# A change to a kernel

A Trainium2 kernel in raw Bass. Each change is traced through the code before it is run; then its result is given, and at the end why.

## The inputs

From the reference program:

~~~python
D_MODEL = 1024
BATCH = 1
SEQ = 256
DEPTH = 1
N_META = 16
ATTN_HEADS = 4
ATTN_HEAD_DIM = 64
ATTN_VALUE_DIM = 2 * ATTN_HEAD_DIM
ATTN_WIDTH = ATTN_HEADS * ATTN_VALUE_DIM
CONV_WIDTH = D_MODEL - ATTN_WIDTH
CONV_K = 3
MIX_WIDTH = ATTN_WIDTH + CONV_WIDTH
IN_PROJ_WIDTH = 3 * ATTN_WIDTH + 3 * CONV_WIDTH
N_EXPERTS = 16
EC_CAPACITY_FACTOR = 2
D_FF_EXPERT = 2 * D_MODEL
ROPE_THETA = 10000.0
Q_BLOCK = 128
NORM_EPS = 1e-6
N_BRANCHES = 4
BRANCH_WIDTH = 512
D_FF = 4 * D_MODEL
DN_HEADS = 4
DN_HEAD_DIM = 128
DN_CONV = 4
DN_CHUNK = 64
MLA_HEADS = 4
MLA_Q_RANK = 256
MLA_KV_RANK = 128
MLA_NOPE = 128
MLA_ROPE = 64
MLA_V = 128
MLA_QK_DIM = MLA_NOPE + MLA_ROPE
SG_GROUPS = 4
SG_GROUP_DIM = 128
SG_CHUNK = 128
FOX_HEADS = 4
FOX_HEAD_DIM = 128
D_IN = sum(IN_SPLITS)
_drawn_inputs = setup_inputs
def setup_inputs(seed=0):
    out = dict(first_inputs(seed))
    for name, value in second_inputs(seed + 1).items():
        if name != "x":
            out[name + "_2"] = value
    return out
def setup_inputs(seed=0):
    import zlib
    import numpy as np
    out = dict(_drawn_inputs(seed))
    spreads = {}
    factors = {'lambda_q1': 8.0,
     'attn_subln_g': 3.729,
     'ffn_norm_g': 3.964,
     'mla_q_norm_g_2': 6.351,
     'mla_kv_norm_g_2': 3.432,
     'mla_qk_q_g_2': 6.075,
     'mla_qk_k_g_2': 6.016,
     'fox_q_norm_g_2': 4.181,
     'fox_k_norm_g_2': 4.613,
     'dn_out_norm_g_2': 3.466,
     'sg_v_norm_g_2': 4.938,
     'sg_b_s_2': 3.411}
    for name, (base, spread) in spreads.items():
        noise = np.random.default_rng([zlib.crc32(name.encode()), seed]).standard_normal(out[name].shape)
        drawn = base * np.exp(spread * noise) if base else spread * noise
        out[name] = __import__('jax').numpy.asarray(drawn.astype(out[name].dtype))
    for name, factor in factors.items():
        out[name] = (out[name] * factor).astype(out[name].dtype)
    return out
~~~

## The kernel

This version passes the check below. Parts that the changes do not touch are left out, as marked.

~~~python
from contextlib import ExitStack
from itertools import cycle
import numpy as np
import concourse.bass as bass
from concourse import mybir
F32 = mybir.dt.float32
F32R = mybir.dt.float32r
I32 = mybir.dt.int32
ALU = mybir.AluOpType
ACT = mybir.ActivationFunctionType
AX = mybir.AxisListType.X
P = 128
D = 1024
L = 272
NM = 16
NE = 16
CAP = 34
EPS = 1e-6
TT = [(16, 128), (144, 128), (0, 16)]
# ... lines 20 to 23 left out
K_TRIC, K_TRI, K_ONE, K_BLK, K_SEL, K_LEV, K_MB, K_INV = 0, 128, 256, 384, 512, 768, 1536, 1792
# ... lines 25 to 45 left out
GATHERED = ((0, 3), (3, 16))
# ... lines 47 to 81 left out
class Signals:
    def __init__(self, new):
        self.new, self.sems, self.count, self.value, self.final = new, {}, {}, {}, False
    def begin(self):
        self.count = dict.fromkeys(self.count, 0)
# ... lines 87 to 91 left out
    def mark(self, name, *event, by=1):
        self.count[name] = self.count.get(name, 0) + by
        if not self.final:
            assert event not in self.value, event
        self.value[event] = (name, self.count[name])
        return self.sem(name), by
    def at(self, *event):
        if not self.final:
            return None, 0
        name, n = self.value[event]
        return self.sem(name), n
    def now(self, name):
        return self.sem(name), self.count.get(name, 0)
# ... lines 105 to 107 left out
    def wait_ge(self, sem, value):
        if sem is not None and self.reached.get(sem.name, 0) < value:
            self.e.wait_ge(sem, value)
            self.reached[sem.name] = value
class Rehearsal:
    def then_inc(self, sem, by):
        return self
    def take(self, *args, **kw):
        return self
    matmul = transpose = activation = copy = mul = tensor_tensor = tensor_scalar = take
    scalar_tensor_tensor = tensor_reduce = tensor_copy = reciprocal = memset = max = match_replace = take
    tensor_tensor_scan = dma_start = take
    def wait_ge(self, sem, value):
        return self
class Banks:
# ... lines 123 to 126 left out
    def put(self, bank, *tile):
        before, self.held[bank] = self.held.get(bank), tile
        self.where[tile] = bank
        return before
    def of(self, *tile):
        return self.where.get(tile, 0)
# ... lines 133 to 137 left out
class Memory:
    def __init__(self, nc):
# ... lines 140 to 143 left out
        self.cst = cst = sb("cst", 0, NCST)
# ... lines 145 to 154 left out
        self.ident = cst[:, C_ID:C_ID + 128]
        self.ones = cst[:, C_ONE:C_ONE + 128]
        self.cosT = cst[:, C_COS:C_COS + L]
        self.sinT = cst[:, C_SIN:C_SIN + L]
        self.rotm = cst[:, C_ROT:C_ROT + 128]
        self.iota = cst[:, C_IOTA:C_IOTA + 64]
        self.wr = vec[:, V_WR:V_WR + 128].rearrange("p (k c) -> p k c", k=8)
# ... lines 162 to 170 left out
        self.ang, self.kk, self.rr = small(64), small(64), small(64)
        self.lt, self.l2, self.l3, self.lam = small(128), small(2), small(2), small(2)
        self.st = small(16)
        self.oss, self.osr = small(12), small(12)
        self.rt, self.m8 = small(12), small(8)
        self.fr = small(16)
        self.spx, self.spa = small2(8), small2(8)
        self.g8, self.lf, self.beta = small2(4), small2(4), small2(4)
        self.ea = small(4)
        self.GC, self.eg, self.ed, self.egl, self.bg = small(40), small(8), small(8), small(16), small(8)
        self.n8 = [small(8), small(8)]
        self.c4 = {key: small(4) for key in [(name, ti) for name in ("fq", "fk", "sg", "q", "k", "on") for ti in range(2)]}
        self.c1 = {key: small(1) for key in [(name, ti) for name in ("cq", "ckv", "kr") for ti in range(2)]}
        self.sr = small(12)
        self.g1 = small(8)
        ring0 = 6440
        self.ring_four = [sb(f"ring{s}", ring0 + 8192 * s, 8192) for s in range(RING // 4)]
        self.ring = [self.ring_four[s // 4][:, 2048 * (s % 4):2048 * (s % 4) + 2048] for s in range(RING)]
        at = [ring0]
        def take(name, n, *dims):
            v = sb(name, at[0], n)
            at[0] += -(-n // 8) * 8
            if len(dims) == 1:
                v = v.rearrange("p (a b) -> p a b", a=dims[0])
            elif len(dims) == 2:
                v = v.rearrange("p (a b c) -> p a b c", a=dims[0], b=dims[1])
            return v
        at[0] = ring0 + 2048 * (WH_SLOT + 2)
        self.kT = take("kT", 4 * L, 4)
        self.qT = take("qT", 4 * L, 4)
        self.Am, self.AT = take("Am", 2 * L, 2), take("AT", 2 * 3 * 128, 2, 3)
        self.cv = take("cv", 2 * L, 2)
        self.Pm, self.up = take("Pm", 4 * L, 2, 2), take("up", 2 * (L + 2), 2)
        self.Osq = take("Osq", 512)
        self.O = take("O", 3 * 512, 3)
        mix0 = at[0]
        self.mixT = take("mixT", 8 * L, 8)
        hnlo = sb("hnlo", at[0], 8 * L, F32R).rearrange("p (a b) -> p a b", a=8)
        ar0 = ring0 + 2048 * RING
        assert at[0] + 8 * L <= ar0
        at[0] = mix0
        self.qraw, self.t1, self.t2 = take("qraw", 2 * L, 2), take("t1", 2 * L, 2), take("t2", 2 * L, 2)
# ... lines 213 to 218 stand in the diff
        self.hnp = [sb("hnhi", at[0], 8 * L, F32R).rearrange("p (a b) -> p a b", a=8), hnlo]
        at[0] += 8 * L
        self.cxs = take("cxs", L)
        self.ring_lo = [sb(f"ringlo{s}", ring0 + 2048 * s, 2048, F32R) for s in range(IN_SLOTS)]
        self.wh = [sb(f"wh{j}", ring0 + 2048 * WH_SLOT + 1024 * j, 1024, F32R) for j in range(4)] + [sb("wh4", junk0, 1024, F32R)]
        self.aT = self.gbc[:, 0:L + 6]
        self.wk = self.gbc[:, 280:280 + 2 * (L + 6)].rearrange("p (a b) -> p a b", a=2)
        at[0] = ar0
        self.XG = take("XG", 8 * 576, 8)
        self.S = sb("S", at[0], 2 * NE * CAP, F32R).rearrange("p (a b c) -> p a b c", a=2, b=NE)
        at[0] += 2 * NE * CAP
        self.GA, self.GT = take("GA", 256, 2), take("GT", 256, 2)
        at[0] = ar0 + 6272
        xn0 = at[0]
        self.Y = take("Y", 1024)
        at[0] += 1024
        self.SL = self.gbc.rearrange("p (q c) -> p q c", q=2)
        self.HT = take("HT", 1024, 8)
        self.HT0 = self.XG[:, :, 416:544]
        self.lg, self.af, self.ps = take("lg", 48, 3), take("af", 48, 3), take("ps", 48, 3)
        assert at[0] <= nc_top
        hi = sb("XNhi", xn0, 2048, F32R).rearrange("p (t c) -> p t c", t=2)
        lo = [sb("XNlo0", xn0 + 2048, 1024, F32R), sb("XNlo1", hx + 2048, 1024, F32R)]
        self.XNp = [[hi[:, ti, :] for ti in range(2)], lo]
        at[0] = ring0
        hr = sb("hr", at[0], 4096, F32R).rearrange("p (q c) -> p q c", q=2)
        self.hT = [hr[:, q, :].rearrange("p (k c) -> p k c", k=8) for q in range(2)]
        self.hT2 = hr.rearrange("p q (k c) -> p k q c", k=8)
        self.BH = hr.rearrange("p q (j c) -> p q j c", j=2)
        late0 = at[0] = ring0 + 4096
        self.R1, self.R4 = take("R1", 4096), take("R4", 4096)
        self.NN = NN = take("NN", 3072)
        self.KG = take("KG", 1024, 2, 4)
        raw0 = at[0]
        assert raw0 == ring0 + 2048 * RAW_SLOT
        self.raw = [sb(f"raw{r}", raw0 + 1024 * r, 1024) for r in range(RAW)]
        at[0] = raw0 + 1024 * RAW
        KW = take("KW", NK2 + NW2)
        self.KW, self.KT, self.VW = KW, KW[:, 0:NK2], KW[:, NK2:NK2 + NW2]
        at[0] = ring0 + 2048 * WP_SLOT
        wp = sb("wp", at[0], WR * 2048, F32R).rearrange("p (w q c) -> p w q c", w=WR, q=2)
        self.wp_hi, self.wp_lo = [wp[:, w, 0, :] for w in range(WR)], [wp[:, w, 1, :] for w in range(WR)]
# ... lines 261 to 321 left out
        at[0] = big0
# ... lines 323 to 329 left out
        at[0] = big0 + 16384 + 4 * 256
# ... lines 331 to 345 left out
        at = (0, 2048, 2048, 0)[i] + m * 256
# ... lines 347 to 361 left out
def pe_program(pe, m, sig, banks):
    e, at, mark = pe.e, sig.at, sig.mark
    PS, ident = m.PS, m.ident
    def room(bank, *tile):
        before = banks.put(bank, *tile)
        if before is not None:
            pe.wait_ge(*at("out", *before))
        return bank
    def idle_run(n, bank, a, b):
        for _ in range(n):
            e.matmul(PS[:, bank, 0:b.shape[1]], a, b, start=True, stop=True)
    pe.wait_ge(*at("zeros"))
    idle_run(13, 7, m.ZD[:, 0:128], m.ZD)
    pe.wait_ge(*at("ident"))
    for ti, (c0, n) in enumerate(TT):
        for half in range(2):
            b = room(2 * ti + half, "hnT1", ti, half)
            pe.wait_ge(*at("xn1", ti))
            for k in range(4):
                c = half * 4 + k
                ins = e.transpose(PS[:, b, k * 128:k * 128 + n], m.XN[0:n, ti, c * 128:c * 128 + 128], ident[0:n, 0:n])
# ... lines 383 to 387 left out
    def proj(tile, bank, j):
        b = room(bank, *tile)
# ... lines 390 to 396 left out
        for ti in range(3):
# ... lines 398 to 407 left out
    def meta_values():
        c0, n = TT[2]
# ... lines 410 to 412 left out
        for k in range(2):
            for g in range(4):
                o = (2 * (g % 2) + k) * 512
                ins = e.matmul(PS[32 * g:32 * g + n, b, :], m.hnT[:, 2 * g + k, c0:c0 + n],
                               m.ring[4 + g // 2][:, o:o + 512], start=(k == 0), stop=(k == 1), tile_position=(0, 32 * g))
        ins.then_inc(*mark("pe_proj", "in", "V", 2))
    def value_piece(p):
        hi, lo = first(8 + p)
        for ti, (c0, n) in enumerate(TT[:2]):
            b = room(6 + ti, "V", ti) if p == 0 else 6 + ti
            for k2 in range(2):
                k = 2 * p + k2
                for q, w in ((0, hi), (1, hi), (0, lo)):
                    ins = e.matmul(PS[:, b, :], m.hnp[q][:, k, c0:c0 + n], w[:, k2, :],
# ... lines 427 to 431 left out
    idle_run(4, 7, ident, m.cst[:, 0:256])
    for ti in range(3):
# ... lines 434 to 441 left out
    def scores(u):
        ti, h = divmod(u, 4)
# ... lines 444 to 453 left out
        c0, n = TT[ti]
        for i in range(2):
# ... lines 456 to 460 left out
            e.matmul(PS[0:n, b, 0:L], m.qT[rows, h, c0:c0 + n], m.kT[rows, h, :], start=True, stop=True).then_inc(*mark("pe_attn", "in", "s", u, i))
    def turn_probs(u):
# ... lines 463 to 465 left out
        for kt, (k0, kn) in enumerate(TT):
            ins = e.transpose(PS[0:kn, b, kt * 128:kt * 128 + n], m.Am[0:n, u % 2, k0:k0 + kn], ident[0:n, 0:n])
        ins.then_inc(*mark("pe_attn", "in", "AT", u))
    def values(u):
        ti, h = divmod(u, 4)
        n = TT[ti][1]
# ... lines 472 to 475 left out
        if ti == 2:
            for kt, (k0, kn) in enumerate(TT):
# ... lines 478 to 482 left out
        for kt, (k0, kn) in enumerate(TT):
# ... lines 484 to 486 left out
    def turn_out(ti):
        c0, n = TT[ti]
        b = room(5 if ti < 2 else 4, "oT", ti)
        pe.wait_ge(*at("o normed", ti))
        if ti == 2:
            e.transpose(PS[:, b, 0:128], m.O[:, 2, 0:128], ident).then_inc(*mark("pe_attn", "in", "oT", 2))
            return
        for h in range(4):
            ins = e.transpose(PS[:, b, h * 128:h * 128 + n], m.O[0:n, ti, h * 128:h * 128 + 128], ident[0:n, 0:n])
# ... lines 496 to 512 left out
            turn_out(0)
    conv(9)
    turn_probs(8)
    conv(10)
    values(8)
    conv(11)
    def out_tile(ti, db, bank):
        c0, n = TT[ti]
        b = room(bank, "wo", ti, db)
        pe.wait_ge(*at("out", "oT", ti))
        for c in range(8):
            if c > 3:
                pe.wait_ge(*at("out", "conv", 3 * (c - 4) + 2))
            pe.wait_ge(*at("w", 12 + c // 2))
            w = m.ring[ring_slot(12 + c // 2)]
            o = (c % 2) * 1024 + db * 512
            ins = e.matmul(PS[0:n, b, :], m.mixT[:, c, c0:c0 + n], w[:, o:o + 512], start=(c == 0), stop=(c == 7))
        ins.then_inc(*mark("pe_out", "in", "wo", ti, db))
    def turn_rows(ti, b0, b1):
        c0, n = TT[ti]
        for half in range(2):
            b = room((b0, b1)[half], "hnT2", ti, half)
            pe.wait_ge(*(at("out", "wo", ti, half) if ti < 2 else at("meta rows")))
            for k in range(4):
                c = half * 4 + k
                ins = e.transpose(PS[:, b, k * 128:k * 128 + n], m.H[0:n, ti, c * 128:c * 128 + 128], ident[0:n, 0:n])
            ins.then_inc(*mark("pe_out", "in", "hnT2", ti, half))
    out_tile(0, 0, 0)
    turn_out(1)
    out_tile(0, 1, 1)
    turn_out(2)
    c0, n = TT[2]
    b = room(5, "wo2")
    pe.wait_ge(*at("out", "oT", 2))
    for c in range(4):
        for g in range(4):
            ch, db = 4 * (g % 2) + c, g // 2
            w = m.ring[ring_slot(12 + ch // 2)]
            o = (ch % 2) * 1024 + db * 512
            ins = e.matmul(PS[32 * g:32 * g + n, b, :], m.mixT[:, ch, c0:c0 + n], w[:, o:o + 512], start=(c == 0), stop=(c == 3),
                           tile_position=(0, 32 * g))
    ins.then_inc(*mark("pe_out", "in", "wo2"))
    turn_rows(0, 6, 7)
# ... lines 556 to 581 stand in the diff
    misc = cycle((5, 6, 7))
    def gather(c, part):
        e0, e1 = GATHERED[part]
        b = room(4 + 2 * part + c % 2, "xg", c, part)
        for ti in range(2):
            pe.wait_ge(*at("xn hi", ti))
            pe.wait_ge(*at("xn lo", ti))
            pe.wait_ge(*at("slots", part))
            for q in range(2):
                ins = e.matmul(PS[:, b, 0:CAP * (e1 - e0)], m.XNp[q][ti][:, c * 128:c * 128 + 128], m.S[:, ti, e0:e1, :],
                               start=(ti == 0 and q == 0), stop=(ti == 1 and q == 1))
        ins.then_inc(*mark("pe_moe", "in", "xg", c, part))
    def gate_up(ex):
        r0 = CAP * ex
        for k in range(8):
            if ex == 0:
                if k < 7:
                    gather(k + 1, 0)
                pe.wait_ge(*at("out", "xg", k, 0))
            elif ex == 1:
                gather(k, 1)
            elif ex == 2:
                pe.wait_ge(*at("xg pad"))
                pe.wait_ge(*at("out", "xg", k, 1))
            for mat in range(2):
                slot = expert_slot(ex, 2 * k + mat)
                s = ring_slot(slot)
                pe.wait_ge(*at("w", brought(slot)))
                if ex == NE - 1 and mat == 0 and k in (2, 4):
                    if k == 2:
                        scatter(7)
                    else:
                        gates(8)
                for q in range(2):
                    b = room(2 * mat + q, "gu", ex, q, mat) if k == 0 else 2 * mat + q
                    for g in range(2):
                        ins = e.matmul(PS[64 * g:64 * g + 64, b, :], m.XG[:, k, r0:r0 + 64],
                                       m.ring[s][:, (2 * g + q) * 512:(2 * g + q) * 512 + 512], start=(k == 0), stop=(k == 7))
                ins.then_inc(*mark("pe_moe", "used", slot))
    def gates(p):
        b = room(next(misc), "gt", p)
        for ti in range(2):
            pe.wait_ge(*at("gated", p, ti))
            ins = e.transpose(PS[:, b, ti * 128:ti * 128 + 128], m.GA[:, ti, :], ident)
# ... lines 626 to 636 left out
    def turn_hidden(ex):
        for q in range(2):
            b = room(next(misc), "ht", ex, q)
            pe.wait_ge(*at("out", "gu", ex, q, 1))
            for i in range(4):
                ins = e.transpose(PS[:, b, i * 128:i * 128 + 128], m.SL[:, q, i * 128:i * 128 + 128], ident)
# ... lines 643 to 674 left out
    def tile3(b, K, lhs, rhs):
        for k in range(K):
            for q, (p1, p2) in enumerate(PASSES):
# ... lines 678 to 691 left out
    def tile_early(i, bank):
        v = [x.rearrange("p (k c) -> p k c", k=8) for x in piece(P_QKV + i)]
        b = room(bank, "qkv", i)
        for k in range(8):
# ... lines 696 to 699 left out
            for q, (p1, p2) in enumerate(PASSES):
# ... lines 701 to 714 left out
    for j in range(4):
        b = room(j, "h1", j)
        for k2 in range(2):
            for ti in range(2):
                pe.wait_ge(*at("out", "sc", 8, ti, j // 2))
                c = 256 * j + 128 * k2
                ins = e.transpose(PS[:, b, 256 * k2 + 128 * ti:256 * k2 + 128 * ti + 128], m.H[:, ti, c:c + 128], ident)
# ... lines 722 to 726 left out
    def nat(s):
# ... lines 728 to 731 left out
        for k2 in range(2):
            k = 2 * s4 + k2
            for ti in range(2):
                b = room(b0 + ti, "nat", g, ti) if k == 0 else b0 + ti
                for q, (p1, p2) in enumerate(PASSES):
# ... lines 737 to 743 left out
    def turn4(srcs, after, *tile, rows=128):
# ... lines 745 to 747 left out
        for i, s in enumerate(srcs):
            ins = e.transpose(PS[0:rows, b, i * 128:i * 128 + 128], s, ident)
        return ins
    for ti in range(2):
# ... lines 752 to 775 left out
    for ti in range(2):
        for w, (src, name) in enumerate(((m.N[:, ti, 0:4], "qn"), (m.N[:, ti, 4:8], "kn"), (m.KB[:, ti], "kb"), (m.QD[:, ti], "qd"))):
            turned = [("out", "N", t_, q) for t_ in range(2) for q in range(3)]
            turn4([src[:, h, :] for h in range(4)], [(name, ti), *turned], "T4", ti, w).then_inc(*mark("pe_gdn", "in", "T4", ti, w))
# ... lines 780 to 783 left out
        for ti in range(2):
# ... lines 785 to 793 left out
    for q in range(2):
        b = room(next(rot), "X0", q)
        pe.wait_ge(*at("level", 0))
        for r in range(4):
            ins = e.transpose(PS[:, b, r * 128:r * 128 + 128], m.M[0][:, 4 * q + r, :], ident)
# ... lines 799 to 805 left out
    def latent_turn(ti):
# ... lines 807 to 809 left out
        for i in range(3):
            ins = e.transpose(PS[:, b, i * 128:i * 128 + 128], m.MS[:, ti, i * 128:i * 128 + 128], ident)
# ... lines 812 to 880 left out
    for ti in range(2):
# ... lines 882 to 884 left out
        ti, r0 = c // 2, 64 * (c % 2)
# ... lines 886 to 922 left out
        for ti in range(2):
# ... lines 924 to 933 left out
        for ti in range(2):
# ... lines 935 to 953 left out
        fox, h, ti = UNITS[u]
# ... lines 955 to 969 left out
    def turn_scores(u):
        ti = UNITS[u][2]
        b = room(next(rot), "pt", u)
        pe.wait_ge(*at("probs", u))
        for kt in range(ti + 1):
            ins = e.transpose(PS[:, b, kt * 128:kt * 128 + 128], m.SCs[u % 4][:, kt * 128:kt * 128 + 128], ident)
        ins.then_inc(*mark("pe_attn2", "in", "pt", u))
    def value(u):
        fox, h, ti = UNITS[u]
# ... lines 979 to 1020 left out
    def quad(k, last, acts, w, name):
        for db in range(2):
            for ti in range(2):
                b = room(4 + 2 * ti + db, name, ti, db) if k == 0 else 4 + 2 * ti + db
                for q, (p1, p2) in enumerate(PASSES):
# ... lines 1026 to 1036 left out
    for j in range(4):
        b = room(j, "h2", j)
        for k2 in range(2):
            for ti in range(2):
                pe.wait_ge(*at("out", "h2o", ti, j // 2))
                c = 256 * j + 128 * k2
                ins = e.transpose(PS[:, b, 256 * k2 + 128 * ti:256 * k2 + 128 * ti + 128], m.H[:, ti, c:c + 128], ident)
# ... lines 1044 to 1051 left out
def act_program(act, m, sig, banks, t):
    e, at, mark, now = act.e, sig.at, sig.mark, sig.now
    PS, H = m.PS, m.H
    e.dma_start(H[:, 0, :], t["x"][:, 0, :]).then_inc(*mark("ld_x0", "x", 0, by=16))
    e.dma_start(H[:, 1, :], t["x"][:, 1, :]).then_inc(*mark("ld_x1", "x", 1, by=16))
    e.dma_start(m.cst[:, 0:256], t["cst"][:, 0:256]).then_inc(*mark("ld_ident", "ident", by=16))
    e.dma_start(H[0:NM, 2, :], t["meta"]).then_inc(*mark("ld_x2", "x", 2, by=16))
    e.dma_start(m.vec[:, 0:NVEC], t["vec"]).then_inc(*mark("ld_vec", "vec", by=16))
    e.dma_start(m.cst[:, 256:], t["cst"][:, 256:]).then_inc(*mark("ld_cst", "rotm", by=16))
    e.dma_start(m.gbc, t["gbc"][0]).then_inc(*mark("ld_gbc", "gbc", 0, by=16))
    for ti, (c0, n) in enumerate(TT):
# ... lines 1063 to 1065 left out
    def first_hi(j):
# ... lines 1067 to 1072 left out
        e.copy(hi, w).then_inc(*mark("act_first", "first hi", j))
    def rows_hi(ti):
        c0, n = TT[ti]
        for half in range(2):
            k4 = slice(4 * half, 4 * half + 4)
            act.wait_ge(*at("out", "hnT1", ti, half))
            e.copy(m.hnp[0][:, k4, c0:c0 + n], m.hnT[:, k4, c0:c0 + n]).then_inc(*mark("act_norm", "hn hi", ti, half))
# ... lines 1080 to 1085 left out
    for n in range(8):
# ... lines 1087 to 1093 left out
        if n == 4:
            act.wait_ge(*at("in", "V", 2))
            e.copy(m.V[0:NM, 2, :], PS[96:96 + NM, banks.of("V", 2), :]).then_inc(*mark("act_proj", "V quarter"))
# ... lines 1097 to 1105 left out
    def turned_probs(u):
# ... lines 1107 to 1112 left out
        e.copy(m.AT[:, u % 2, 0:2, 0:n], src).then_inc(*mark("act_attn", "AT half", u))
        e.copy(m.AT[0:NM, u % 2, 2, 0:n], PS[0:NM, b, 256:256 + n]).then_inc(*mark("act_attn", "out", "AT", u))
# ... lines 1115 to 1124 left out
    def out_row(ti):
        w = 512 if ti < 2 else 128
        act.wait_ge(*at("in", "o", ti))
        e.copy(m.O[:, ti, 0:w], PS[:, 7, 0:w]).then_inc(*mark("act_attn", "out", "o", ti))
    def conv_x(i):
# ... lines 1130 to 1133 left out
        e.copy(m.cxs, PS[:, b, 0:L]).then_inc(*mark("act_attn", "out", "conv", i))
# ... lines 1135 to 1137 left out
    for ti in range(2):
        act.wait_ge(*at("in", "V", ti))
        e.copy(m.V[:, ti, :], PS[:, banks.of("V", ti), :]).then_inc(*mark("act_proj", "out", "V", ti))
    for u in range(9):
        if u > 0:
            turned_probs(u - 1)
            exps(u)
        if u % 3 == 0:
            conv_x(u)
        if u in (4, 8):
            out_row(u // 4 - 1)
        if u < 7:
            first_hi(17 + u)
    conv_x(9)
    turned_probs(8)
    out_row(2)
    def square(ti):
        n = TT[ti][1]
        act.wait_ge(*at("in", "conv", 11))
        act.wait_ge(*now("act_out"))
        e.activation(m.junk[0:n, :], H[0:n, ti, :], ACT.Square, accum_out=m.ss[0:n, ti:ti + 1]).then_inc(*mark("act_out", "ss2", ti))
    def normed_hi(ti):
        act.wait_ge(*at("xn2", ti))
        act.wait_ge(*at("in", "o", 2))
        e.copy(m.XNp[0][ti], m.XN[:, ti, :]).then_inc(*mark("act_out", "xn hi", ti))
    def normed_turned(ti):
        c0, n = TT[ti]
        b = banks.of("hnT2", ti, 0)
        act.wait_ge(*at("in", "hnT2", ti, 0))
        src = PS[:, b, :].rearrange("p (k c) -> p k c", k=4)[:, :, 0:n]
        e.copy(m.hnT[:, 0:4, c0:c0 + n], src).then_inc(*mark("act_out", "out", "hnT2", ti, 0))
    act.wait_ge(*at("out", "wo", 0, 0))
    act.wait_ge(*at("out", "wo", 0, 1))
    act.wait_ge(*at("cos"))
    square(0)
    normed_hi(0)
    b = banks.of("wo2")
    act.wait_ge(*at("in", "wo2"))
    act.wait_ge(*at("in", "oT", 2))
    for g in range(1, 4):
        e.copy(m.O[0:NM, g - 1, :], PS[32 * g:32 * g + NM, b, :]).then_inc(*mark("act_out", "wo2 quarter", g))
    normed_turned(0)
# ... lines 1180 to 1197 stand in the diff
            if n >= WR:
                act.wait_ge(*at(*piece_done(n - WR)))
            e.copy(m.wp_hi[n % WR], m.raw[raw_turn(n) % RAW]).then_inc(*mark("act_split", "hi", n))
    n0 = CAP * GATHERED[0][1]
    for c in range(8):
        b = banks.of("xg", c, 0)
        act.wait_ge(*at("in", "xg", c, 0))
        e.copy(m.XG[:, c, 0:n0], PS[:, b, 0:n0]).then_inc(*mark("act_moe", "out", "xg", c, 0))
    for ex in range(NE):
        for q in range(2):
            act.wait_ge(*at("used", expert_slot(ex, 14)))
            if ex > 0:
                act.wait_ge(*at("in", "ht", ex - 1, q))
            e.activation(m.SL[:, q, :], PS[:, banks.of("gu", ex, q, 0), :], ACT.Silu).then_inc(*mark("act_moe", "out", "gu", ex, q, 0))
        b = banks.of("ht", ex, 0)
        act.wait_ge(*at("in", "ht", ex, 0))
        if ex > 0:
            act.wait_ge(*at("used", expert_slot(ex - 1, 23)))
        e.copy((m.HT if ex > 0 else m.HT0)[:, 0:4, :], PS[:, b, :].rearrange("p (k c) -> p k c", k=4)).then_inc(*mark("act_moe", "out", "ht", ex, 0))
        p, par = divmod(ex, 2) if ex < NE - 1 else (8, 0)
        act.wait_ge(*at("used", expert_slot(ex, 23)))
        if ex == 0:
            act.wait_ge(*at("in", "xg", 7, 1))
        if p > 0:
            act.wait_ge(*at("in", "sc", p - 1, 1, 1))
        e.copy(m.Y[64 * par:64 * par + 64, 0:512], PS[0:64, 4, :]).then_inc(*mark("act_moe", "y", ex, 0))
        if ex < NE - 1:
            e.copy(m.Y[64 * par:64 * par + 64, 512:1024], PS[64:128, 4, :]).then_inc(*mark("act_moe", "out", "y", ex))
    for n in range(3):
        hi(n)
    for k in range(8):
        act.wait_ge(*at("in", "h1", k // 2))
        e.mul(m.hTu[0][:, k, :], PS[:, banks.of("h1", k // 2), 256 * (k % 2):256 * (k % 2) + 256],
              m.g1[:, k:k + 1]).then_inc(*mark("act_norm2", "early hi", k))
    def row_sums(src, c, *event):
        act.wait_ge(*now("act_sums"))
        e.activation(m.JKf, src, ACT.Square, accum_out=c).then_inc(*mark("act_sums", "sums", *event))
    for ti in range(2):
        for db in range(2):
            act.wait_ge(*at("out", "sc", 8, ti, db))
        row_sums(H[:, ti, :], m.fr[:, ti:ti + 1], "h", ti)
    hi(3)
    e.dma_start(m.SW, t["sgw"]).then_inc(*mark("ld_sgw", "sgw", by=16))
    for ti in range(2):
        act.wait_ge(*at("hg", ti))
        row_sums(m.XB[:, ti, :], m.fr[:, 2 + ti:3 + ti], "hg", ti)
    def conv_in(i):
# ... lines 1245 to 1248 left out
        e.copy(m.cb[:, i % EARLY, 3:259], PS[:, banks.of("qkv", i), 0:256]).then_inc(*mark("act_conv", "out", "qkv", i))
# ... lines 1250 to 1256 left out
    for i in range(12):
# ... lines 1258 to 1260 left out
        if i == 2:
            for j in range(4):
                act.wait_ge(*at("out", "h1", j))
                e.copy(m.hT[0][:, 2 * j:2 * j + 2, :], m.tmp[:, 2 * j:2 * j + 2, :]).then_inc(*mark("act_norm2", "h1 hi", j))
# ... lines 1265 to 1268 left out
    def nat_out(g):
        for ti in range(2):
            src = PS[:, banks.of("nat", g, ti), :]
            act.wait_ge(*(at("in", "nat", g, 0) if ti == 0 else at("nat", 4 * g + 3)))
            if g == 0:
                ins = e.copy(m.MS[:, ti, 0:MISC], src[:, 0:MISC])
# ... lines 1275 to 1280 left out
            else:
                ins = e.copy(m.F[:, g - 4, ti, :], src)
# ... lines 1283 to 1300 left out
    for ti in range(2):
        if ti == 1:
            act.wait_ge(*at("in", "N", 1, 0))
            e.copy(m.N[:, 1, 0:4, :], PS[:, banks.of("N", 1, 0), :].rearrange("p (g c) -> p g c", g=4)).then_inc(*mark("act_gdn", "out", "N", 1, 0))
# ... lines 1305 to 1309 left out
    for ti in range(2):
# ... lines 1311 to 1320 left out
    def sums(parts, c, *event):
        for g, v in enumerate(parts):
# ... lines 1323 to 1337 left out
    for ti in range(2):
        for w in (0, 2):
            act.wait_ge(*at("in", "T4", ti, w))
            e.copy(m.T4[:, w, :, ti * 128:ti * 128 + 128], PS[:, banks.of("T4", ti, w), :].rearrange("p (g c) -> p g c", g=4)).then_inc(*mark("act_gdn", "out", "T4", ti, w))
        nat(13 + ti)
    for ti in range(2):
# ... lines 1344 to 1351 left out
    for ti in range(2):
# ... lines 1353 to 1355 left out
    def sg_turn(ti):
        act.wait_ge(*at("in", "bt", 2, ti))
        e.copy(m.BT(2)[:, :, ti * 128:ti * 128 + 128], PS[:, banks.of("bt", 2, ti), :].rearrange("p (g c) -> p g c", g=4)).then_inc(*mark("act_side", "out", "bt", 2, ti))
# ... lines 1359 to 1413 left out
    for n in range(1, 6):
# ... lines 1415 to 1421 left out
        e.copy(m.T1[:, 0:4, :], PS[:, banks.of("T1", n, 0), :].rearrange("p (r c) -> p r c", r=4)).then_inc(*mark("act_gdn", "out", "T1", n, 0))
        if n > 1:
            for q in range(2):
                act.wait_ge(*at("in", "XT", n - 1, q))
                e.copy(m.XT[:, 4 * q:4 * q + 4, :], PS[:, banks.of("XT", n - 1, q), :].rearrange("p (r c) -> p r c", r=4)).then_inc(*mark("act_gdn", "out", "XT", n - 1, q))
        fill(2 * n)
    gate(2)
    for q in range(2):
# ... lines 1430 to 1432 left out
        e.copy(m.U[:, 4 * q:4 * q + 4, :], PS[:, banks.of("U", 0, q), :].rearrange("p (r c) -> p r c", r=4)).then_inc(*mark("act_gdn", "out", "U", 0, q))
    for c in range(4):
        rows = slice(64 * (c % 2), 64 * (c % 2) + 64)
        act.wait_ge(*at("in", "go", c))
        e.copy(m.ON[rows, c // 2, :, :], PS[rows, banks.of("go", c), :].rearrange("p (h d) -> p h d", h=4)).then_inc(*mark("act_gdn", "out", "go", c))
# ... lines 1438 to 1443 left out
    def latent_q():
        for ti in range(2):
            for nb in range(2):
# ... lines 1447 to 1450 left out
                e.copy(m.MQ[:, ti, 2 * nb:2 * nb + 2, :], src).then_inc(*mark("act_side", "out", "mq", ti, nb))
    def latent_kv():
        for ti in range(2):
            for nb in range(2):
                act.wait_ge(*at("in", "mkv", ti, nb))
                src = PS[:, banks.of("mkv", ti, nb), :].rearrange("p (h d) -> p h d", h=2)
                e.copy(m.MK[:, ti, 2 * nb:2 * nb + 2, :], src[:, :, 0:128]).then_inc(*mark("act_side", "mk", ti, nb))
                e.copy(m.MV[:, ti, 2 * nb:2 * nb + 2, :], src[:, :, 128:256]).then_inc(*mark("act_side", "out", "mkv", ti, nb))
# ... lines 1459 to 1468 left out
    def turned_scores(u):
# ... lines 1470 to 1473 left out
        e.copy(m.PTs[u % 4][:, 0:nk], PS[:, banks.of("pt", u), 0:nk]).then_inc(*mark("act_attn2", "out", "pt", u))
    def value(u):
        fox, h, ti = UNITS[u]
        act.wait_ge(*at("in", "ov", u))
        e.copy(m.BT(3 if fox else 1)[:, h, ti * 128:ti * 128 + 128], PS[:, banks.of("ov", u), 0:128]).then_inc(*mark("act_attn2", "out", "ov", u))
    def query_turn(ti):
# ... lines 1480 to 1483 left out
        e.copy(m.Q2[0:64, :, tsl], PS[0:64, banks.of("q2", ti), :].rearrange("p (g c) -> p g c", g=4)).then_inc(*mark("act_side", "out", "q2", ti))
    def key_turn(ti):
# ... lines 1486 to 1489 left out
        e.copy(m.K2[0:64, :, tsl], PS[0:64, banks.of("k2", ti), :].rearrange("p (g c) -> p g c", g=4)).then_inc(*mark("act_side", "out", "k2", ti))
# ... lines 1491 to 1512 left out
    for ti in range(2):
        act.wait_ge(*at("out", "bt", 0, ti))
    act.wait_ge(*at("in", "sc2", 15))
    e.copy(m.B0[:, 0, :], m.BTf[:, 1024 * BPOS[0]:1024 * BPOS[0] + 1024]).then_inc(*mark("act_merge", "branch hi", 0))
    for n in range(25, 32):
        gate(n)
    def branch_hi(i):
# ... lines 1520 to 1527 left out
        e.copy(m.BH[:, 0, i % 2, :], m.BTf[:, 1024 * BPOS[i]:1024 * BPOS[i] + 1024]).then_inc(*mark("act_merge", "branch hi", i))
# ... lines 1529 to 1546 left out
    def hidden_hi(i):
        act.wait_ge(*at("squared", i))
        e.copy(m.fh[0][:, i, :], m.RL[:, i % 8, 1, :]).then_inc(*mark("act_ff", "ff hi", i))
    for i in range(32):
# ... lines 1551 to 1554 left out
        e.copy(m.RL[:, i % 8, 0, :], PS[:, banks.of("ff1", i), 256:512]).then_inc(*mark("act_ff", "ff right", i))
# ... lines 1556 to 1564 left out
        for ti in range(2):
# ... lines 1566 to 1590 left out
def dve_program(dve, m, sig, banks, t):
    e, at, mark, now = dve.e, sig.at, sig.mark, sig.now
    PS, H = m.PS, m.H
# ... lines 1594 to 1596 left out
    for ti, (c0, n) in enumerate(TT):
# ... lines 1598 to 1601 left out
        e.tensor_scalar(m.XN[0:n, ti, :], H[0:n, ti, :], rs, None, ALU.mult).then_inc(*mark("dve_norm", "xn1", ti))
    dve.wait_ge(*at("vec"))
    for ti, (c0, n) in enumerate(TT):
        for half in range(2):
# ... lines 1606 to 1608 left out
            e.tensor_tensor(m.hnT[:, half * 4:half * 4 + 4, c0:c0 + n], src, g, ALU.mult).then_inc(*mark("dve_norm", "out", "hnT1", ti, half))
# ... lines 1610 to 1614 left out
    for ti, (c0, n) in enumerate(TT):
        for half in range(2):
            hn, hi, lo = (v[:, half * 4:half * 4 + 4, c0:c0 + n] for v in (m.hnT, *m.hnp))
# ... lines 1618 to 1630 left out
    for i, (c, src) in enumerate(((C1, ang), (C2, rr), (C3, rr))):
# ... lines 1632 to 1644 left out
    e.tensor_tensor(m.wr, m.wr, bc(m.cst[:, C_FG:C_FG + 8], 2, 16), ALU.mult).then_inc(*mark("dve_norm", "router gains"))
    e.tensor_tensor(m.g1, m.cst[:, C_GF:C_GF + 8], m.cst[:, C_N1:C_N1 + 8], ALU.mult).then_inc(*mark("dve_norm", "gains"))
# ... lines 1647 to 1746 left out
    def out_turned(ti):
        c0, n = TT[ti]
        dve.wait_ge(*at("in", "oT", ti))
        src = PS[:, banks.of("oT", ti), 0:512 if ti < 2 else 128].rearrange("p (h c) -> p h c", h=4)[:, :, 0:n]
        e.tensor_scalar(m.mixT[:, 0:4, c0:c0 + n], src,
# ... lines 1752 to 1768 left out
    conv(11)
    out_turned(1)
    out_sums(2)
    out_normed(2)
    def mean(ti):
        n = TT[ti][1]
        dve.wait_ge(*at("ss2", ti))
        e.tensor_scalar(m.rs[0:n, ti:ti + 1], m.ss[0:n, ti:ti + 1], 1.0 / D, EPS, ALU.mult, ALU.add).then_inc(*mark("dve_out", "ms2", ti))
    def normed(ti):
        n = TT[ti][1]
        rs = m.rs[0:n, ti:ti + 1]
        dve.wait_ge(*at("rs2", ti))
        dve.wait_ge(*at("gbc", 0))
        e.scalar_tensor_tensor(m.XN[0:n, ti, :], H[0:n, ti, :], rs, m.gbc[0:n, :], ALU.mult, ALU.mult).then_inc(*mark("dve_out", "xn2", ti))
    def normed_lo(ti):
        dve.wait_ge(*at("xn hi", ti))
        e.tensor_tensor(m.XNp[1][ti], m.XN[:, ti, :], m.XNp[0][ti].bitcast(F32), ALU.subtract).then_inc(*mark("dve_out", "xn lo", ti))
    def normed_turned(ti):
        c0, n = TT[ti]
        dve.wait_ge(*at("in", "hnT2", ti, 1))
        src = PS[:, banks.of("hnT2", ti, 1), :].rearrange("p (k c) -> p k c", k=4)[:, :, 0:n]
        e.tensor_copy(m.hnT[:, 4:8, c0:c0 + n], src).then_inc(*mark("dve_out", "out", "hnT2", ti, 1))
    def residual(ti, db):
        hv = H[:, ti, db * 512:db * 512 + 512]
        dve.wait_ge(*at("in", "wo", ti, db))
        e.tensor_tensor(hv, hv, PS[:, banks.of("wo", ti, db), :], ALU.add).then_inc(*mark("dve_out", "out", "wo", ti, db))
    residual(0, 0)
    residual(0, 1)
    out_turned(2)
    mean(0)
    normed(0)
    normed_lo(0)
    b = banks.of("wo2")
    dve.wait_ge(*at("in", "wo2"))
    h0, h1 = H[0:NM, 2, 0:512], H[0:NM, 2, 512:1024]
    dve.wait_ge(*at("wo2 quarter", 3))
    e.tensor_tensor(h0, h0, PS[0:NM, b, :], ALU.add).then_inc(*mark("dve_out", "out", "wo2"))
    e.tensor_tensor(h1, h1, m.O[0:NM, 1, :], ALU.add).then_inc(*mark("dve_out", "meta part"))
    dve.wait_ge(*now("dve_out"))
    e.tensor_tensor(h0, h0, m.O[0:NM, 0, :], ALU.add).then_inc(*mark("dve_out", "meta half"))
    e.tensor_tensor(h1, h1, m.O[0:NM, 2, :], ALU.add).then_inc(*mark("dve_out", "meta rows"))
    normed_turned(0)
    mean(2)
# ... lines 1812 to 1819 stand in the diff
        rmax = m.rt[0:n, 4 * ti:4 * ti + 1]
        dve.wait_ge(*at("in", "lg", ti))
        e.tensor_reduce(rmax, PS[0:n, banks.of("lg", ti), 0:16], AX, ALU.max, negate=True).then_inc(*mark("dve_out", "logit max raw", ti))
        dve.wait_ge(*at("rs2", ti))
        dve.wait_ge(*now("dve_out"))
        e.tensor_scalar(rmax, rmax, m.rs[0:n, ti:ti + 1], None, ALU.mult).then_inc(*mark("dve_out", "logit max", ti))
    for ti in (0, 2, 1):
        n = TT[ti][1]
        rsum, rinv = (m.rt[0:n, 4 * ti + q:4 * ti + q + 1] for q in (1, 2))
        dve.wait_ge(*at("out", "lg", ti))
        e.reciprocal(rinv, rsum).then_inc(*mark("dve_out", "aff inverse", ti))
        dve.wait_ge(*now("dve_out"))
        e.tensor_scalar(m.af[0:n, ti, :], m.lg[0:n, ti, :], rinv, None, ALU.mult).then_inc(*mark("dve_out", "aff", ti))
    aT, wk = m.aT, m.wk
    dve.wait_ge(*at("in", "affT"))
    e.tensor_copy(aT[0:16, 0:L], PS[0:16, banks.of("affT"), 0:L]).then_inc(*mark("dve_route", "out", "affT"))
    e.memset(aT[0:16, L:L + 6], 2.0).then_inc(*mark("dve_route", "pad"))
    cur = aT
    for r in range(5):
        nxt = wk[:, r % 2, :]
        dve.wait_ge(*now("dve_route"))
        e.max(m.m8[0:16, :], cur[0:16, :]).then_inc(*mark("dve_route", "max8", r))
        dve.wait_ge(*now("dve_route"))
        e.match_replace(nxt[0:16, :], m.m8[0:16, :], cur[0:16, :], -1.0).then_inc(*mark("dve_route", "taken", r))
        cur = nxt
    mk, cs, fin = wk[0:16, 1, 0:L], aT[0:16, 0:L], wk[0:16, 0, 0:L]
    dve.wait_ge(*now("dve_route"))
# ... lines 1847 to 1857 stand in the diff
            event = ("slots", part) if ti else ("slots half", part)
            e.tensor_tensor(m.S[:, ti, e0:e1, :], bc(m.iota[:, 0:CAP], 1, e1 - e0), bc(m.ps[:, ti, e0:e1], 2, CAP), ALU.is_equal).then_inc(*mark("dve_route", *event))
    dve.wait_ge(*at("xn lo", 1))
    e.memset(m.XG[:, :, NE * CAP:576], 0.0).then_inc(*mark("dve_route", "xg pad"))
    e.memset(m.GA, 0.0).then_inc(*mark("dve_route", "ga zero"))
    def lo(n):
        if n < P_END:
            dve.wait_ge(*at("hi", n))
            e.tensor_tensor(m.wp_lo[n % WR], m.raw[raw_turn(n) % RAW], m.wp_hi[n % WR].bitcast(F32), ALU.subtract).then_inc(*mark("dve_split", "lo", n))
    def scattered(p):
        for db in range(2):
            for ti in range(2):
                hv = H[:, ti, db * 512:db * 512 + 512]
                dve.wait_ge(*at("in", "sc", p, ti, db))
                e.tensor_tensor(hv, hv, PS[:, banks.of("sc", p, ti, db), :], ALU.add).then_inc(*mark("dve_moe", "out", "sc", p, ti, db))
    dve.wait_ge(*now("dve_route"))
    def gates(p, slots, aff):
        for ti in range(2):
            if p > 0:
                dve.wait_ge(*at("in", "gt", p - 1))
            e.tensor_tensor(m.GA[:, ti, :].rearrange("p (e s) -> p e s", e=2)[:, :, 0:CAP], slots[:, ti], bc(aff[:, ti], 2, CAP), ALU.mult).then_inc(*mark("dve_moe", "gated", p, ti))
        dve.wait_ge(*at("in", "gt", p))
        if p == 8:
            dve.wait_ge(*at("in", "sc", 7, 1, 1))
        e.tensor_copy(m.GT, PS[:, banks.of("gt", p), 0:256].rearrange("p (t c) -> p t c", t=2)).then_inc(*mark("dve_moe", "out", "gt", p))
    for ex in range(NE):
        p = ex // 2
        if ex == 1:
            for c in range(8):
                dve.wait_ge(*at("in", "xg", c, 1))
                c0, c1 = CAP * GATHERED[1][0], CAP * NE
                e.tensor_copy(m.XG[:, c, c0:c1], PS[:, banks.of("xg", c, 1), 0:c1 - c0]).then_inc(*mark("dve_moe", "out", "xg", c, 1))
        if ex == NE - 1:
            scattered(7)
            gates(8, bc(m.S[:, :, ex, :].bitcast(F32), 2, 2), bc(m.af[:, 0:2, ex], 2, 2))
        for q in range(2):
            dve.wait_ge(*at("out", "gu", ex, q, 0))
            dve.wait_ge(*at("used", expert_slot(ex, 15)))
            e.tensor_tensor(m.SL[:, q, :], m.SL[:, q, :], PS[:, banks.of("gu", ex, q, 1), :], ALU.mult).then_inc(*mark("dve_moe", "out", "gu", ex, q, 1))
        if ex % 2 == 0:
            if ex >= 2:
                scattered(p - 1)
            gates(p, m.S[:, :, 2 * p:2 * p + 2, :].bitcast(F32), m.af[:, 0:2, 2 * p:2 * p + 2])
# ... lines 1901 to 1908 left out
    def turned(k):
        j = k // 2
        return PS[:, banks.of("h1", j), 256 * (k % 2):256 * (k % 2) + 256], m.g1[:, k:k + 1]
    for k in range(8):
        src, g = turned(k)
# ... lines 1914 to 1917 left out
    for ti in range(2):
        e.tensor_tensor(m.XB[:, ti, :], H[:, ti, :], m.gbc, ALU.mult).then_inc(*mark("dve_norm2", "hg", ti))
    for ti in range(2):
# ... lines 1921 to 1924 left out
    for ti in range(2):
# ... lines 1926 to 1931 left out
    for ti in range(2):
# ... lines 1933 to 1936 left out
        e.tensor_scalar(m.ZD[:, 128 * ti:128 * ti + 128], m.ident, z, None, ALU.mult).then_inc(*mark("dve_norm2", "diagonal", ti))
# ... lines 1938 to 1941 left out
    for k in range(8):
        src, g = turned(k)
# ... lines 1944 to 1976 left out
    for ti in range(2):
# ... lines 1978 to 2025 left out
    for ti in range(2):
        c = m.n8[ti]
        s_ = slice(4 * ti, 4 * ti + 4)
        N = m.N
# ... lines 2030 to 2042 left out
    for ti in range(2):
# ... lines 2044 to 2051 left out
        for ti in range(2):
# ... lines 2053 to 2143 left out
    for q in range(2):
        dve.wait_ge(*at("in", "X0", q))
        e.tensor_tensor(m.X[:, 4 * q:4 * q + 4, :], bc(m.ident, 1, 4), PS[:, banks.of("X0", q), :].rearrange("p (r c) -> p r c", r=4), ALU.subtract).then_inc(*mark("dve_gdn", "out", "X0", q))
    dve.wait_ge(*at("level", 0))
    e.tensor_tensor(m.XT, bc(m.ident, 1, 8), m.M[0], ALU.subtract).then_inc(*mark("dve_gdn", "XT 0"))
# ... lines 2149 to 2173 left out
        ti, r0 = c // 2, 64 * (c % 2)
# ... lines 2175 to 2207 left out
        for ti in range(2):
# ... lines 2209 to 2234 left out
        fox, h, ti = UNITS[u]
# ... lines 2236 to 2330 left out
        for ti in range(2):
# ... lines 2332 to 2364 left out
        for ti in range(2):
# ... lines 2366 to 2369 left out
def pool_program(pool, m, sig, banks, t):
    e, at, mark, now = pool.e, sig.at, sig.mark, sig.now
    mhalf, KT, VW = m.mhalf, m.KT, m.VW
    pool.wait_ge(*at("mhalf"))
    for ti, (c0, n) in enumerate(TT):
# ... lines 2375 to 2387 left out
    for ti, (c0, n) in enumerate(TT):
# ... lines 2389 to 2398 left out
    for ti in (0, 2, 1):
        c0, n = TT[ti]
# ... lines 2401 to 2406 left out
    e.tensor_tensor(m.XNp[1][1], m.XN[:, 1, :], m.XNp[0][1].bitcast(F32), ALU.subtract).then_inc(*mark("pool_first", "xn lo", 1))
# ... lines 2408 to 2414 left out
        for ti in range(2):
# ... lines 2416 to 2431 left out
    for name, table, o in (("q", m.rope_q, W_QG + 128), ("k", m.rope_k, W_KG + 128)):
        g1, g2 = (bc(VW[:, o + 32 * i:o + 32 * i + 32], 1, 2) for i in range(2))
        for i, (a, g) in enumerate(((m.cosN, g1), (m.sinN, g2), (m.cosN, g2), (m.sinN, g1))):
            e.tensor_tensor(table[:, i], a, g, ALU.mult).then_inc(*mark("pool_side", "table", name, i))
    for ti in range(2):
        power(m.n8[ti], 8, "n8", ti)
    def turned(out, x, table, w, *event):
        x1, x2 = x[..., 0:32], x[..., 32:64]
        for i, (a, t_) in enumerate(zip((x1, x2, x2, x1), table)):
            pool.wait_ge(*now("pool_side"))
            e.tensor_tensor(w[i], a, t_, ALU.mult).then_inc(*mark("pool_side", "turned part", i, *event))
        pool.wait_ge(*now("pool_side"))
        e.tensor_tensor(out[..., 0:32], w[0], w[1], ALU.subtract).then_inc(*mark("pool_side", "turned first", *event))
        e.tensor_tensor(out[..., 32:64], w[2], w[3], ALU.add).then_inc(*mark("pool_side", *event))
    for ti in range(2):
        pool.wait_ge(*at("out", "nat", 0, ti))
        turned(m.KR[:, ti, :], m.MS[:, ti, 384:448], [m.rope_k[:, i, ti, :] for i in range(4)], [m.kr_w[:, i, :] for i in range(4)], "k rotated", ti)
    def level_mask(n):
        pool.wait_ge(*now("pool_side"))
        mask = KT[:, K_LEV + 128 * n:K_LEV + 128 * n + 128]
        e.tensor_tensor(m.M[n % 2], m.LT, bc(mask, 1, 8), ALU.mult).then_inc(*mark("pool_side", "level", n))
    for ti in range(2):
# ... lines 2454 to 2478 left out
    for ti in range(2):
        power(m.c4["on", ti], 4, "on", ti)
    def queries_turned(ti):
# ... lines 2482 to 2484 left out
        turned(x, x, [bc(m.rope_q[:, i, ti, :], 1, 4) for i in range(4)], m.rope_w, "q rotated", ti)
    for ti in range(2):
# ... lines 2487 to 2496 left out
def sp_program(sp, m, sig, banks, t):
    e, at, mark = sp.e, sig.at, sig.mark
# ... lines 2499 to 2527 left out
    def fetch(i, src):
# ... lines 2529 to 2532 left out
        elif i == 1:
            sp.wait_ge(*at("ident"))
# ... lines 2535 to 2584 left out
        m.PS = ctx.enter_context(nc.psum_tensor("PS", [P, 8, 512], F32))
        sig = Signals(lambda name: ctx.enter_context(nc.semaphore(name)))
        banks = Banks()
# ... lines 2588 to 2610 left out
def pack_T(w):
    K, N = w.shape
    return np.ascontiguousarray(w.reshape(K // 128, 128, N // 256, 256).transpose(2, 1, 0, 3)).reshape(N // 256, 128, -1)
def pack_N(w):
    K, N = w.shape
# ... lines 2616 to 2621 left out
def pack_R(w):
    K, N = w.shape
# ... lines 2624 to 2626 left out
def layout(i):
# ... lines 2628 to 2630 left out
    a["cst"] = constants()
    a["cst"][:, C_GF:C_GF + 8] = col(i["final_norm_g"])
    a["cst"][:, C_N1:C_N1 + 8] = col(i["norm1_g_2"][0])
    a["cst"][:, C_FG:C_FG + 8] = col(i["ffn_norm_g"][0])
# ... lines 2635 to 2649 left out
    for j, n in enumerate(("lambda_q1", "lambda_k1", "lambda_q2", "lambda_k2")):
# ... lines 2651 to 2702 left out
~~~

## The check

Each version is built for the chip and then run in the instruction-level simulator with its race detector on. The run must end, and the outputs must be finite and agree with the reference within bounds. A version can fail by a data race, a semaphore race, a deadlock, NaN or inf, wrong values, a read of memory that it has not written, or a refusal by the build. The simulator fills memory that was never written with NaN and refuses most reads of bytes that still belong to an earlier tile.

## Change 1, to the kernel above

~~~diff
--- before.py
+++ after.py
@@ -213,6 +213,7 @@
         at[0] = ar0
         self.XN = take("XN", 3072, 3)
         self.V = sb("V", ar0, 3 * 512).rearrange("p (a b) -> p a b", a=3)
+        self.lgT = self.XN[:, 2, 0:144]
         self.hnT = take("hnT", 8 * L, 8)
         junk0 = at[0]
         self.junk = take("junk", 1024)
@@ -556,26 +557,48 @@
     out_tile(1, 0, 2)
     turn_rows(2, 0, 1)
     out_tile(1, 1, 3)
-    turn_rows(1, 2, 3)
-    def logits(ti, bank):
+    def logits_turned(k0):
+        b = room(4, "lgT") if k0 == 0 else 4
+        pe.wait_ge(*at("router gains"))
+        for ti in (0, 2):
+            pe.wait_ge(*at("out", "hnT2", ti, k0 // 4))
+        for k in range(k0, k0 + 4):
+            ins = e.matmul(PS[0:16, b, 0:144], m.wr[:, k, :], m.hnT[:, k, 0:144], start=(k == 0), stop=(k == 7))
+        if k0 == 4:
+            ins.then_inc(*mark("pe_out", "in", "lgT"))
+    def logits(k0):
+        c0, n = TT[1]
+        b = room(6, "lg", 1) if k0 == 0 else 6
+        pe.wait_ge(*at("out", "hnT2", 1, k0 // 4))
+        for k in range(k0, k0 + 4):
+            ins = e.matmul(PS[0:n, b, 0:16], m.hnT[:, k, c0:c0 + n], m.wr[:, k, :], start=(k == 0), stop=(k == 7))
+        if k0 == 4:
+            ins.then_inc(*mark("pe_out", "in", "lg", 1))
+    def turn_logits(ti, bank):
         c0, n = TT[ti]
         b = room(bank, "lg", ti)
-        pe.wait_ge(*at("router gains"))
-        for k in range(8):
-            pe.wait_ge(*at("out", "hnT2", ti, k // 4))
-            ins = e.matmul(PS[0:n, b, 0:16], m.hnT[:, k, c0:c0 + n], m.wr[:, k, :], start=(k == 0), stop=(k == 7))
-        ins.then_inc(*mark("pe_out", "in", "lg", ti))
-    logits(0, 4)
-    logits(2, 5)
-    logits(1, 6)
+        pe.wait_ge(*at("out", "lgT"))
+        e.transpose(PS[0:n, b, 0:16], m.lgT[0:16, c0:c0 + n], ident[0:16, 0:16]).then_inc(*mark("pe_out", "in", "lg", ti))
+    logits_turned(0)
+    turn_rows(1, 2, 3)
+    logits_turned(4)
+    logits(0)
+    turn_logits(0, 5)
+    turn_logits(2, 0)
+    logits(4)
     b = room(7, "affT")
     for ti, (c0, n) in enumerate(TT):
         pe.wait_ge(*at("aff", ti))
         ins = e.transpose(PS[0:16, b, c0:c0 + n], m.af[0:n, ti, :], ident[0:n, 0:n])
     ins.then_inc(*mark("pe_out", "in", "affT"))
     b = room(7, "ranksT")
-    idle_run(5, 0, ident, m.cst[:, 0:512])
-    pe.wait_ge(*at("ranks"))
+    idle_run(4, 0, ident, m.cst[:, 0:512])
+    bm = room(6, "maskT")
+    pe.wait_ge(*at("mask"))
+    for ti, (c0, n) in enumerate(TT[:2]):
+        ins = e.transpose(PS[0:n, bm, ti * 16:ti * 16 + 16], m.wk[0:16, 1, c0:c0 + n], ident[0:16, 0:16])
+    ins.then_inc(*mark("pe_out", "in", "maskT"))
+    pe.wait_ge(*at("count"))
     for ti, (c0, n) in enumerate(TT[:2]):
         ins = e.transpose(PS[0:n, b, ti * 16:ti * 16 + 16], m.aT[0:16, c0:c0 + n], ident[0:16, 0:16])
     ins.then_inc(*mark("pe_out", "in", "ranksT"))
@@ -1180,18 +1203,21 @@
     act.wait_ge(*at("meta rows"))
     square(2)
     normed_turned(2)
+    normed_turned(1)
     act.wait_ge(*at("out", "wo", 1, 0))
     act.wait_ge(*at("out", "wo", 1, 1))
     square(1)
-    normed_turned(1)
+    act.wait_ge(*at("in", "lgT"))
+    e.copy(m.lgT[0:16, :], PS[0:16, banks.of("lgT"), 0:144]).then_inc(*mark("act_out", "out", "lgT"))
     for ti in (0, 2, 1):
         c0, n = TT[ti]
         b = banks.of("lg", ti)
-        if ti == 1:
-            normed_hi(1)
         act.wait_ge(*at("logit max", ti))
         e.activation(m.lg[0:n, ti, :], PS[0:n, b, 0:16], ACT.Exp, bias=m.rt[0:n, 4 * ti:4 * ti + 1], scale=m.rs[0:n, ti:ti + 1],
                      accum_out=m.rt[0:n, 4 * ti + 1:4 * ti + 2]).then_inc(*mark("act_out", "out", "lg", ti))
+    normed_hi(1)
+    act.wait_ge(*at("in", "maskT"))
+    e.copy(m.lg[:, 0:2, :], PS[:, banks.of("maskT"), 0:32].rearrange("p (t c) -> p t c", t=2)).then_inc(*mark("act_out", "out", "maskT"))
     def hi(n):
         if n < P_END:
             act.wait_ge(*at("raw", raw_turn(n)))
@@ -1812,8 +1838,8 @@
     residual(1, 0)
     normed_turned(2)
     residual(1, 1)
+    normed_turned(1)
     mean(1)
-    normed_turned(1)
     normed(1)
     for ti in (0, 2, 1):
         n = TT[ti][1]
@@ -1847,11 +1873,10 @@
     e.tensor_scalar(mk, fin, -1.0, None, ALU.is_equal).then_inc(*mark("dve_route", "mask"))
     dve.wait_ge(*now("dve_route"))
     e.tensor_tensor_scan(cs, m.ones[0:16, 0:1].broadcast_to([16, L]), mk, 0.0, ALU.mult, ALU.add).then_inc(*mark("dve_route", "count"))
-    dve.wait_ge(*now("dve_route"))
-    e.tensor_tensor(cs, cs, mk, ALU.mult).then_inc(*mark("dve_route", "ranks"))
     b = banks.of("ranksT")
     dve.wait_ge(*at("in", "ranksT"))
-    e.tensor_copy(m.ps[:, 0:2, :], PS[:, b, 0:32].rearrange("p (t c) -> p t c", t=2)).then_inc(*mark("dve_route", "out", "ranksT"))
+    dve.wait_ge(*at("out", "maskT"))
+    e.tensor_tensor(m.ps[:, 0:2, :], m.lg[:, 0:2, :], PS[:, b, 0:32].rearrange("p (t c) -> p t c", t=2), ALU.mult).then_inc(*mark("dve_route", "out", "ranksT"))
     dve.wait_ge(*now("dve_route"))
     for part, (e0, e1) in enumerate(GATHERED):
         for ti in range(2):
~~~

### Trace

1. The hunks in order.
- Memory: new name `lgT = self.XN[:, 2, 0:144]`, no new space.
- PE: tiles 0 and 2 get logits through `lgT` (bank 4, out [16, 144]) and then transposes into bank 5 (ti 0) and bank 0 (ti 2). Tile 1 stays direct in bank 6, in two halves. `turn_rows(1, 2, 3)` moves after `logits_turned(0)`. A `maskT` transpose enters bank 6, `ranksT` now waits for "count", and the idle run drops from 5 to 4 matmuls.
- ACT: `normed_turned(1)` moves before `square(1)`, an `lgT` copy is added, `normed_hi(1)` moves after the exps, and maskT is copied to `m.lg[:, 0:2, :]`.
- DVE: `normed_turned(1)` moves before `mean(1)`. The "ranks" product goes, and a product of `m.lg` and PSUM replaces the copy into `m.ps`.

2. Are the bytes of `lgT` free? XN starts at ar0 and spans 3072 words, so `lgT` is words 2048..2191. V ends at 1536 and hnT begins at 3072. The printed second norm calls `normed(0)` and `normed(1)` only, and `turn_rows` reads H, so row 2 was last used by the first norm. PE read that before it raised "in lgT", which ACT awaits before its copy. XG overlays these words (k=3 covers 1728..2303). Its ACT copies wait for "in xg", raised by gathers later in PE's queue than `turn_logits`, and the tensor engine page of the Trainium skill says MATMULs complete in program order. The DVE pad memset writes `XG[:, :, 544:576]`, which at k=3 is 2272..2303, clear of 2191. The overlay is ordered.

3. Shapes of the turned product. `m.wr[:, k, :]` is [128, 16] and `m.hnT[:, k, 0:144]` is [128, 144], giving `PS[0:16, 4, 0:144]`. TT places tile 2 at columns 0..15 and tile 0 at 16..143. `turn_logits(0)` reads 16:144 into 128 partitions, and `turn_logits(2)` reads 0:16 into 16. Both use `ident[0:16, 0:16]`, and all operands are F32 in SBUF. The ACT copy fills all 144 columns on partitions 0..15, so no unwritten byte is read.

4. Does each half wait for its data? For k0=0, k 0..3 needs "out hnT2" half 0 of tiles 0 and 2, written by ACT as `hnT[:, 0:4]`. For k0=4, half 1 comes from DVE as `hnT[:, 4:8]`. The waits use `k0 // 4`, giving 0 and 1. `logits(0)` and `logits(4)` do likewise for tile 1. "router gains" is awaited in the first call and PE keeps that knowledge. Meanwhile ACT and DVE write columns 144:272, disjoint from 0:144.

5. Open accumulation groups. Bank 4 stays open across `turn_rows(1)`, which writes banks 2 and 3. Bank 6 stays open across transposes into banks 5 and 0. The PSUM page says a `first_mm` clears only its own bank, so neither partial sum loses its bits.

6. Bank holders, by `room`. Bank 4 was oT 2 and waits for its out. Bank 5 was wo2, whose out follows "wo2 quarter" 3. Bank 0 was hnT2 (2, 0). Bank 6 was hnT2 (0, 0), then lg 1, then maskT waits for "out lg 1". Gathers of part 0 in banks 4 and 5 wait for out lgT and out lg 0. Part 1 in banks 6 and 7 waits for out maskT and out ranksT.

7. Does the idle run on bank 0, which calls no `room`, trample lg 2? The affT transposes before it wait for `at("aff", ti)` for all three tiles. "aff" 2 comes after DVE's wait for "out lg 2", the exp, and DVE's own max read precedes that exp through "logit max". Both readers are finished.

8. Deadlock. PE needs "out hnT2" (2, 0) in `logits_turned(0)`. ACT produces it in `normed_turned(2)`, ahead of `normed_turned(1)`, from `turn_rows(2)`, already issued by PE. ACT then waits for "in hnT2" (1, 0), which needs only residual(1, 0), done on DVE before `normed_turned(2)`. DVE does residual(1, 1) before its `normed_turned(1)`, so PE's half 1 can proceed. DVE's `mean(1)` waits for ACT's `square(1)`, which needs only the residuals and ACT's earlier work. `logits_turned(4)` needs DVE's halves for tiles 0 and 2, both earlier. ACT's `lgT` copy releases `turn_logits`, DVE takes the max, and the exps follow. No cycle shows.

9. Moving `normed_hi(1)` later: who needs "xn hi" 1? Pool's `XNp[1][1]` subtraction and the gathers use it. DVE's pad memset waits for "xn lo" 1, after the slots. The exps need rs2 and "logit max" rather than xn hi. Pool's subtraction follows its rs2 loop; its waiting line is left out and untouched by this diff. XN row 1 stays intact until the pad, which waits for the low part.

10. Mask path. Rounds 0..4 alternate wk[0], wk[1], wk[0], wk[1], wk[0], so `fin` is wk[0] and `mk` is wk[1], which PE transposes at columns 16..143 and 144..271 after "mask". The scan only reads wk[1] meanwhile. `cs` sits in `aT` and is transposed after "count". The removed DVE self-wait guarded the in-place product; the replacement reads PSUM and `m.lg`, guarded by "in ranksT" and "out maskT".

11. Is `m.lg` still wanted when ACT overwrites it? DVE's last read makes "aff". PE's affT waits for every aff, DVE's copy waits for affT, the mask follows, and maskT follows the mask. The ACT write is therefore behind all aff reads and its own exps. Both maskT transposes have n=128, so the copy reads 128 written partitions by 32 columns. The later printed gates read `m.af` and `m.S`, not lg.

12. Legality and value. The new product has one SBUF and one PSUM input and writes F32 to SBUF; the PSUM page allows one PSUM tensor input for VectorE. ACT reads PSUM legally. count times mask after transposing equals the old ranks, small integers, so `m.ps` is the same.

13. Is S placed over live data? S starts at ar0+4608 and reaches 5696, across hnT and junk. Its write follows "in ranksT", after all PE reads of hnT. `square(1)` wrote junk before the lgT copy, the exps and the aff chain. That order holds.

14. Event names. "in lg" is marked once per tile, and "lgT" and "maskT" once each. No printed line still asks for "ranks"; left-out lines cannot be checked.

15. No fault was found. The riskiest new accesses are the reuse of `m.lg` for the mask, closed by `pe.wait_ge(*at("mask"))` behind the aff chain, and bank 0 under the idle run, closed by `pe.wait_ge(*at("aff", ti))`. The forecast is a pass, with the remaining doubt in unseen lines.

Verdict before the run: it passes the check (chance of passing: 89 in 100).

### Result

The version passed the check. It also gave the right result on a Trainium2 chip.

## Why change 1 passed

A near version failed with a data race:

~~~text
PsumBankConflict: PSUM bank conflict (core 0): Activation READ(PS) and the earlier PE WRITE(PS) both use PSUM bank 7, partitions 0-31, and nothing orders them: the earlier instruction is PE instruction #782 and engine Activation is only synchronized with PE instructions through #780.
Prior Instruction I-5634 :  PE Matmult out=[dt.float32@PS_set+3600:[[4096, 128], [1, 16]]] in=[dt.float32@sb_cst_49_set:[[992, 16], [1, 16]], dt.float32@sb_gbc_51_set+144:[[1024, 16], [1, 128]]] start_tensor_calc=True stop_tensor_calc=True is_transpose=True tile_size=(32, 128) tile_position=(0, 0)  update:S[pe_out]++1
[cut]
~~~

From that version to this one:

~~~diff
--- before.py
+++ after.py
@@ -594,7 +594,8 @@
     b = room(7, "ranksT")
     idle_run(4, 0, ident, m.cst[:, 0:512])
+    bm = room(6, "maskT")
     pe.wait_ge(*at("mask"))
     for ti, (c0, n) in enumerate(TT[:2]):
-        ins = e.transpose(PS[0:n, b, 32 + ti * 16:48 + ti * 16], m.wk[0:16, 1, c0:c0 + n], ident[0:16, 0:16])
+        ins = e.transpose(PS[0:n, bm, ti * 16:ti * 16 + 16], m.wk[0:16, 1, c0:c0 + n], ident[0:16, 0:16])
     ins.then_inc(*mark("pe_out", "in", "maskT"))
     pe.wait_ge(*at("count"))
@@ -1217,5 +1218,5 @@
     normed_hi(1)
     act.wait_ge(*at("in", "maskT"))
-    e.copy(m.lg[:, 0:2, :], PS[:, banks.of("ranksT"), 32:64].rearrange("p (t c) -> p t c", t=2)).then_inc(*mark("act_out", "mask turned"))
+    e.copy(m.lg[:, 0:2, :], PS[:, banks.of("maskT"), 0:32].rearrange("p (t c) -> p t c", t=2)).then_inc(*mark("act_out", "out", "maskT"))
     def hi(n):
         if n < P_END:
@@ -1875,5 +1876,5 @@
     b = banks.of("ranksT")
     dve.wait_ge(*at("in", "ranksT"))
-    dve.wait_ge(*at("mask turned"))
+    dve.wait_ge(*at("out", "maskT"))
     e.tensor_tensor(m.ps[:, 0:2, :], m.lg[:, 0:2, :], PS[:, b, 0:32].rearrange("p (t c) -> p t c", t=2), ALU.mult).then_inc(*mark("dve_route", "out", "ranksT"))
     dve.wait_ge(*now("dve_route"))
~~~

The tightest place is the pair of maskT and ranksT transposes. After raising "in maskT", PE waits only for "count" and then writes ranksT into bank 7, with nothing tying that write to ACT's copy of the mask. The copy is harmless because `bm = room(6, "maskT")` puts the mask in bank 6, while `b = room(7, "ranksT")` holds the ranks.

The near version put the mask in columns 32 to 63 of bank 7, beside the ranks. Its message names the pair: an ACT READ and a PE WRITE in bank 7, partitions 0-31. The PE output offset 3600 is 7 × 512 + 16, so it is the second ranksT transpose, at columns 16 to 31. ACT was synchronized only through #780, and the write is #782. Disjoint columns did not help. The PSUM page states the rule: two engines may not touch one bank and quadrant together, whatever the addresses.

Bank 6 is also safe at both ends. `room` makes maskT wait for "out" of lg 1, and the next tile that takes bank 6, whichever it is, waits for "out" of maskT. DVE reads bank 7 after "in ranksT" and multiplies by `m.lg` after "out maskT".

The passing version ran correctly on a chip; the near version on a chip is not run.

The trace in hindsight. Step 6 decided it by placing maskT in bank 6 and ranksT in bank 7, but no step asked whether ACT's mask read meets PE's ranks write, and step 15 named other risks as the greatest.

Step 8 is false once. "needs only residual(1, 0)" omits `logits_turned(0)`, which precedes `turn_rows(1, 2, 3)` on PE and waits for "router gains" and "out hnT2" of tiles 0 and 2. The later "needs only the residuals and ACT's earlier work" holds: `square(0)` has already made ACT wait for "in conv 11".

Step 2 has a gap. At k=3, lgT lies under XG columns 320 to 463, outside the part-0 ACT copies (0 to 101); part-1 copies and HT0 reach it.

Step 6 names the part-1 gathers as the tiles that follow maskT and ranksT, which the printed lines do not show. `gates(0)` draws a bank from `misc = cycle((5, 6, 7))` before `gate_up(1)`, since DVE waits for "in gt" 0 ahead of its part-1 copies, and `turn_hidden(0)` may do so too. The order is safe either way, because `room` ties each taker to the holder before it.

Step 9 says that XN row 1 stays intact until the pad. ACT's part-0 copy at k=2 writes words 1152 to 1253, inside that row (1024 to 2047), and no printed line puts it behind the pad; it is safe because its gather waits for "xn lo" 1.

Steps 9 and 14 leaned on left-out lines; the pass settles those doubts for this run.

To carry over. When a change adds a PSUM tile that one engine evacuates while PE goes on to the next tile, check that the two lie in different banks (or quadrants) or are ordered by a wait; disjoint columns of one bank are not enough.
